# Half-precision operands for the gate, relative-bias and sum-of-squares matmuls, with a new order for the lead-in instructions

A Trainium2 kernel in Tile, reviewed for correctness before it was run.

## The reference

~~~python
import math
import jax, jax.numpy as jnp
from jax import lax
import numpy as np
D_MODEL = 1024
BATCH = 1
SEQ = 512
DEPTH = 2
N_A_LAYERS = DEPTH // 2
N_B_LAYERS = DEPTH - N_A_LAYERS
N_HEADS = 16
HEAD_DIM = 64
N_KV_GROUPS = 4
HEADS_PER_GROUP = N_HEADS // N_KV_GROUPS
D_FF = 4 * D_MODEL
CONV_WIDTH = 3
CMP_BLOCK = 32
CMP_STRIDE = 16
SEL_BLOCK = 64
SEL_TOP_N = 16
WINDOW = 512
PHI_HIDDEN = 256
N_BUCKETS = 32
MAX_DISTANCE = 128
Q_BLOCK = 128
EPS = 1e-6
NEG_INF = -1e30
FORCED_SCORE = 1e9
kernel_name = "yoco_shortconv_nsa_hybrid"
def rms_norm(x, g):
    xf = x.astype(jnp.float32)
    y = xf * lax.rsqrt(jnp.mean(xf * xf, axis=-1, keepdims=True) + EPS)
    return (y * g.astype(jnp.float32)).astype(x.dtype)
def t5_bucket(dist):
    dist = jnp.maximum(dist, 0)
    max_exact = N_BUCKETS // 2
    logd = jnp.log(jnp.maximum(dist, 1).astype(jnp.float32) / max_exact)
    large = max_exact + (logd / math.log(MAX_DISTANCE / max_exact)
                         * (N_BUCKETS - max_exact)).astype(jnp.int32)
    large = jnp.minimum(large, N_BUCKETS - 1)
    return jnp.where(dist < max_exact, dist, large)
def short_conv_mixer(h, w_in, conv_w, w_out):
    S = h.shape[1]
    b_gate, c_gate, u = jnp.split(h @ w_in, 3, axis=-1)
    v = c_gate * u
    vp = jnp.pad(v, ((0, 0), (CONV_WIDTH - 1, 0), (0, 0)))
    conv = sum(conv_w[k] * vp[:, k:k + S] for k in range(CONV_WIDTH))
    return (b_gate * conv) @ w_out
def squared_relu_mlp(h, w1, w2):
    return jnp.square(jax.nn.relu(h @ w1)) @ w2
def compress_blocks(t, pe, w1, w2):
    B, S, G, dh = t.shape
    chunks = t.reshape(B, S // CMP_STRIDE, CMP_STRIDE, G, dh)
    blocks = jnp.concatenate([chunks[:, :-1], chunks[:, 1:]], axis=2)
    blocks = blocks + pe[None, None, :, None, :]
    n_cmp = blocks.shape[1]
    flat = jnp.moveaxis(blocks, 2, 3).reshape(B, n_cmp, G, CMP_BLOCK * dh)
    return jax.nn.silu(flat @ w1) @ w2
def nsa_shared_kv(h, w_kv, cmp_pe_k, cmp_pe_v, phi_k_w1, phi_k_w2, phi_v_w1, phi_v_w2):
    B, S, _ = h.shape
    kv = (h @ w_kv).reshape(B, S, 6, N_KV_GROUPS, HEAD_DIM)
    k_raw, v_raw = kv[:, :, 0], kv[:, :, 1]
    k_sel, v_sel = kv[:, :, 2], kv[:, :, 3]
    k_win, v_win = kv[:, :, 4], kv[:, :, 5]
    k_cmp = compress_blocks(k_raw, cmp_pe_k, phi_k_w1, phi_k_w2)
    v_cmp = compress_blocks(v_raw, cmp_pe_v, phi_v_w1, phi_v_w2)
    return (k_cmp, v_cmp, k_sel, v_sel, k_win, v_win)
def nsa_attention(q, gates, k_cmp, v_cmp, k_sel, v_sel, k_win, v_win, rel_bias):
    B, S, G, Hg, dh = q.shape
    n_cmp = k_cmp.shape[1]
    n_selb = S // SEL_BLOCK
    top_n = min(SEL_TOP_N, n_selb)
    n_qb = S // Q_BLOCK
    bias_g = rel_bias.reshape(N_BUCKETS, G, Hg)
    cmp_end = jnp.arange(n_cmp) * CMP_STRIDE + CMP_BLOCK - 1
    ratio = SEL_BLOCK // CMP_STRIDE
    span = CMP_BLOCK // CMP_STRIDE
    offs = (jnp.arange(ratio)[:, None] - jnp.arange(span)[None, :]).reshape(-1)
    map_idx = ratio * jnp.arange(n_selb)[:, None] + offs[None, :]
    map_ok = (map_idx >= 0) & (map_idx < n_cmp)
    map_idx = jnp.clip(map_idx, 0, n_cmp - 1)
    k_sel_bg = jnp.transpose(k_sel.reshape(B, n_selb, SEL_BLOCK, G, dh), (0, 3, 1, 2, 4))
    v_sel_bg = jnp.transpose(v_sel.reshape(B, n_selb, SEL_BLOCK, G, dh), (0, 3, 1, 2, 4))
    k_win_p = jnp.pad(k_win, ((0, 0), (WINDOW, 0), (0, 0), (0, 0)))
    v_win_p = jnp.pad(v_win, ((0, 0), (WINDOW, 0), (0, 0), (0, 0)))
    b_ix = jnp.arange(B)[:, None, None, None]
    g_ix = jnp.arange(G)[None, None, :, None]
    jb = jnp.arange(n_selb)
    def one_block(qb):
        t0 = qb * Q_BLOCK
        qt = lax.dynamic_slice_in_dim(q, t0, Q_BLOCK, axis=1)
        gt = lax.dynamic_slice_in_dim(gates, t0, Q_BLOCK, axis=1)
        pos = t0 + jnp.arange(Q_BLOCK)
        d_c = pos[:, None] - cmp_end[None, :]
        valid_c = d_c >= 0
        bias_c = jnp.transpose(bias_g[t5_bucket(d_c)], (0, 2, 3, 1)).astype(jnp.float32)
        logit_c = jnp.einsum('bqghd,bngd->bqghn', qt, k_cmp).astype(jnp.float32) + bias_c[None]
        logit_c = jnp.where(valid_c[None, :, None, None, :], logit_c, NEG_INF)
        has_any = jnp.any(valid_c, axis=-1).astype(jnp.float32)
        p_c = jax.nn.softmax(logit_c, axis=-1) * has_any[None, :, None, None, None]
        o_c = jnp.einsum('bqghn,bngd->bqghd', p_c.astype(v_cmp.dtype), v_cmp)
        imp = p_c.sum(axis=3)
        imp_s = jnp.sum(jnp.where(map_ok, jnp.take(imp, map_idx, axis=-1), 0.0), axis=-1)
        cb = pos // SEL_BLOCK
        forced = (jb[None, :] == 0) | (jb[None, :] == cb[:, None]) | (jb[None, :] == cb[:, None] - 1)
        future = jb[None, :] > cb[:, None]
        score = jnp.where(forced[None, :, None, :], FORCED_SCORE, imp_s)
        score = jnp.where(future[None, :, None, :], NEG_INF, score)
        top_s, top_idx = lax.top_k(score, top_n)
        blk_ok = top_s > NEG_INF * 0.5
        ks = k_sel_bg[b_ix, g_ix, top_idx].reshape(B, Q_BLOCK, G, top_n * SEL_BLOCK, dh)
        vs = v_sel_bg[b_ix, g_ix, top_idx].reshape(B, Q_BLOCK, G, top_n * SEL_BLOCK, dh)
        kpos = (top_idx[..., None] * SEL_BLOCK + jnp.arange(SEL_BLOCK)).reshape(B, Q_BLOCK, G, -1)
        blk_ok_k = jnp.repeat(blk_ok, SEL_BLOCK, axis=-1)
        d_s = pos[None, :, None, None] - kpos
        valid_s = blk_ok_k & (d_s >= 0)
        bias_s = jnp.transpose(bias_g[t5_bucket(d_s), g_ix], (0, 1, 2, 4, 3)).astype(jnp.float32)
        logit_s = jnp.einsum('bqghd,bqgkd->bqghk', qt, ks).astype(jnp.float32) + bias_s
        logit_s = jnp.where(valid_s[:, :, :, None, :], logit_s, NEG_INF)
        p_s = jax.nn.softmax(logit_s, axis=-1)
        o_s = jnp.einsum('bqghk,bqgkd->bqghd', p_s.astype(vs.dtype), vs)
        kw = lax.dynamic_slice_in_dim(k_win_p, t0, Q_BLOCK + WINDOW, axis=1)
        vw = lax.dynamic_slice_in_dim(v_win_p, t0, Q_BLOCK + WINDOW, axis=1)
        wpos = t0 - WINDOW + jnp.arange(Q_BLOCK + WINDOW)
        d_w = pos[:, None] - wpos[None, :]
        valid_w = (d_w >= 0) & (d_w < WINDOW) & (wpos[None, :] >= 0)
        bias_w = jnp.transpose(bias_g[t5_bucket(d_w)], (0, 2, 3, 1)).astype(jnp.float32)
        logit_w = jnp.einsum('bqghd,bkgd->bqghk', qt, kw).astype(jnp.float32) + bias_w[None]
        logit_w = jnp.where(valid_w[None, :, None, None, :], logit_w, NEG_INF)
        p_w = jax.nn.softmax(logit_w, axis=-1)
        o_w = jnp.einsum('bqghk,bkgd->bqghd', p_w.astype(vw.dtype), vw)
        o = gt[..., 0:1] * o_c + gt[..., 1:2] * o_s + gt[..., 2:3] * o_w
        return o.astype(q.dtype)
    o = lax.map(one_block, jnp.arange(n_qb))
    return jnp.moveaxis(o, 0, 1).reshape(B, S, G, Hg, dh)
def nsa_mixer(h, w_qg, w_o, shared, rel_bias):
    B, S, _ = h.shape
    qg = h @ w_qg
    q = qg[..., :N_HEADS * HEAD_DIM].reshape(B, S, N_KV_GROUPS, HEADS_PER_GROUP, HEAD_DIM)
    q = q * (HEAD_DIM ** -0.5)
    gates = jax.nn.sigmoid(qg[..., N_HEADS * HEAD_DIM:].astype(jnp.float32))
    gates = gates.reshape(B, S, N_KV_GROUPS, HEADS_PER_GROUP, 3)
    k_cmp, v_cmp, k_sel, v_sel, k_win, v_win = shared
    o = nsa_attention(q, gates, k_cmp, v_cmp, k_sel, v_sel, k_win, v_win, rel_bias)
    return o.reshape(B, S, N_HEADS * HEAD_DIM) @ w_o
def setup_inputs(seed: int = 0) -> dict:
    key = jax.random.key(seed)
    ks = jax.random.split(key, 22)
    f32 = jnp.float32
    D, H, G, dh = D_MODEL, N_HEADS, N_KV_GROUPS, HEAD_DIM
    def nrm(k, shape, scale):
        return jax.random.normal(k, shape, f32) * scale
    return {
        "x": nrm(ks[0], (BATCH, SEQ, D), 1.0),
        "rel_bias": nrm(ks[1], (N_BUCKETS, H), 0.5),
        "norm_mix": 1.0 + nrm(ks[2], (DEPTH, D), 0.1),
        "norm_mlp": 1.0 + nrm(ks[3], (DEPTH, D), 0.1),
        "mlp_w1": nrm(ks[4], (DEPTH, D, D_FF), D ** -0.5),
        "mlp_w2": nrm(ks[5], (DEPTH, D_FF, D), 0.5 * D_FF ** -0.5),
        "a_w_in": nrm(ks[6], (N_A_LAYERS, D, 3 * D), D ** -0.5),
        "a_conv_w": nrm(ks[7], (N_A_LAYERS, CONV_WIDTH, D), CONV_WIDTH ** -0.5),
        "a_w_out": nrm(ks[8], (N_A_LAYERS, D, D), D ** -0.5),
        "kv_norm": 1.0 + nrm(ks[9], (D,), 0.1),
        "w_kv": nrm(ks[10], (D, 6 * G * dh), D ** -0.5),
        "cmp_pe_k": nrm(ks[11], (CMP_BLOCK, dh), 0.1),
        "cmp_pe_v": nrm(ks[12], (CMP_BLOCK, dh), 0.1),
        "phi_k_w1": nrm(ks[13], (CMP_BLOCK * dh, PHI_HIDDEN), (CMP_BLOCK * dh) ** -0.5),
        "phi_k_w2": nrm(ks[14], (PHI_HIDDEN, dh), PHI_HIDDEN ** -0.5),
        "phi_v_w1": nrm(ks[15], (CMP_BLOCK * dh, PHI_HIDDEN), (CMP_BLOCK * dh) ** -0.5),
        "phi_v_w2": nrm(ks[16], (PHI_HIDDEN, dh), PHI_HIDDEN ** -0.5),
        "b_w_qg": nrm(ks[17], (N_B_LAYERS, D, H * dh + 3 * H), D ** -0.5),
        "b_w_o": nrm(ks[18], (N_B_LAYERS, H * dh, D), (H * dh) ** -0.5),
        "final_norm": 1.0 + nrm(ks[19], (D,), 0.1),
    }
def reference(x, rel_bias, norm_mix, norm_mlp, mlp_w1, mlp_w2, a_w_in, a_conv_w, a_w_out,
              kv_norm, w_kv, cmp_pe_k, cmp_pe_v, phi_k_w1, phi_k_w2, phi_v_w1, phi_v_w2,
              b_w_qg, b_w_o, final_norm):
    shared = None
    for layer in range(DEPTH):
        h = rms_norm(x, norm_mix[layer])
        if layer < N_A_LAYERS:
            x = x + short_conv_mixer(h, a_w_in[layer], a_conv_w[layer], a_w_out[layer])
        else:
            i = layer - N_A_LAYERS
            x = x + nsa_mixer(h, b_w_qg[i], b_w_o[i], shared, rel_bias)
        x = x + squared_relu_mlp(rms_norm(x, norm_mlp[layer]), mlp_w1[layer], mlp_w2[layer])
        if layer == N_A_LAYERS - 1:
            shared = nsa_shared_kv(rms_norm(x, kv_norm), w_kv, cmp_pe_k, cmp_pe_v,
                                   phi_k_w1, phi_k_w2, phi_v_w1, phi_v_w2)
    return rms_norm(x, final_norm)
_drawn_inputs = setup_inputs
def setup_inputs(seed=0):
    import zlib
    import numpy as np
    out = dict(_drawn_inputs(seed))
    spreads = {}
    factors = {'kv_norm': 3.348, 'cmp_pe_k': 8.0, 'cmp_pe_v': 3.63}
    for name, (base, spread) in spreads.items():
        noise = np.random.default_rng([zlib.crc32(name.encode()), seed]).standard_normal(out[name].shape)
        drawn = base * np.exp(spread * noise) if base else spread * noise
        out[name] = __import__('jax').numpy.asarray(drawn.astype(out[name].dtype))
    for name, factor in factors.items():
        out[name] = (out[name] * factor).astype(out[name].dtype)
    return out
~~~

## The kernel before

This version passed the check below.

Parts that the change does not touch are left out, as marked.

~~~python
import math
from contextlib import nullcontext, ExitStack
import numpy as np
import concourse.bass as bass
import concourse.tile as tile
from concourse import mybir
from concourse._compat import with_exitstack
F32 = mybir.dt.float32
F16 = mybir.dt.float16
AF = mybir.ActivationFunctionType
OP = mybir.AluOpType
PSUM = bass.MemoryType.PSUM
DRAM = bass.MemoryType.DRAM
S, D, F, H, G, DH = 512, 1024, 4096, 16, 4, 64
EPS = 1e-6
SW = 256.0
SW2 = 1024.0
SX = 4.0
SY = 16.0
SR = 16.0
SQ = 64.0
SK = 4.0
SP = 1024.0
SV = 16.0
SO = 16.0
SL = SQ * SK
NEG = -1e30 * SL
PAD = 143
EXT = PAD + S
TW = 528
RS = 34
def onehot_buckets():
    dist = np.arange(S).astype(np.int32)
    logd = np.log(np.maximum(dist, 1).astype(np.float32) / np.float32(16))
    large = 16 + (logd / np.float32(math.log(128 / 16)) * np.float32(16)).astype(np.int32)
# ... lines 36 to 38 left out
def body(ctx, tc, x, rel_bias, norm_mix, norm_mlp, mlp_w1, mlp_w2, a_w_in, a_conv_w, a_w_out,
# ... lines 40 to 42 left out
    PE, ACT, DVE, POOL = nc.tensor, nc.scalar, nc.vector, nc.gpsimd
    pool = lambda name, **k: tc.tile_pool(name=name, bufs=1, **k)
    const = ctx.enter_context(pool("const"))
    wpool = ctx.enter_context(pool("weights"))
    work = ctx.enter_context(pool("work"))
    psum = ctx.enter_context(pool("psum", space=PSUM))
    dram = ctx.enter_context(pool("dram", space=DRAM))
    turn = [0]
    def bank(tag, shape=(128, 512)):
        n = {"a": 2, "b": 2, "c": 2, "d": 1, "e": 1}[tag]
        return psum.tile(list(shape), F32, name=tag, bufs=n)
    def acc():
        turn[0] += 1
        return bank("aabbcc"[turn[0] % 6])
    pieces = []
    def cols(w, c0, n, scale, k0=0, kn=8):
        pieces.append((w[k0 * 128:(k0 + kn) * 128, c0:c0 + n].rearrange("(c p) n -> p c n", p=128),
                       (kn, n), scale))
    def up_pair(w, m):
        v = w.rearrange("(c p) (j m n) -> p c j m n", p=128, j=2, n=128)
        for k in (0, 4):
            pieces.append((v[:, k:k + 4, :, m, :], (4, 256), SW))
    def down_blocks(w, p, half):
        v = w.rearrange("(j c p) n -> c p j n", j=2, p=128)
        for c in range(8 * half, 8 * half + 8, 2):
            pieces.append(([v[c + k, :, :, p * 256:(p + 1) * 256] for k in range(2)], None, SW2))
    def mlp_pieces(layer):
        for half in range(2):
            for p in range(8 * half, 8 * half + 8):
                up_pair(mlp_w1[layer], p)
            for p in range(4):
                down_blocks(mlp_w2[layer], p, half)
    def block(w, c0, scale=SW, k0=0, kn=8):
        for k in range(k0, k0 + kn, 4):
            cols(w, c0, 256, scale, k, 4)
    def blocks(w, c0, scale):
        v = w.rearrange("(c j p) n -> c p j n", j=2, p=128)
        for c in range(0, 4, 2):
            pieces.append(([v[c + k, :, :, c0:c0 + 256] for k in range(2)], None, scale))
    BY_SEVEN = ((2, 2), (3, 0), (3, 2))
    v = a_w_in[0].rearrange("(c p) (s n) -> c p s n", p=128, s=3)
    for c in range(8):
        pieces.append((v[c, :, :, 0:256], (3, 256), SW))
    for p in range(1, 4):
        for i, part in enumerate((1, 2, 0)):
            (blocks if (p, i) in BY_SEVEN else block)(a_w_in[0], part * D + p * 256, SW)
    for p in range(4):
        block(a_w_out[0], p * 256)
    mlp_pieces(0)
    for part in (2, 4):
        block(w_kv, part * 256)
    block(b_w_qg[0], 0)
    for part in (3, 5):
        block(w_kv, part * 256)
    cols(b_w_qg[0], 1024, 48, SW)
    whole = len(pieces)
    block(w_kv, 0)
    block(b_w_qg[0], 256)
    for k in (0, 8):
        block(phi_k_w1, 0, SW, k, 4)
        cols(w_kv, 256, 256, SW, k // 2, 4)
        block(phi_k_w1, 0, SW, k + 4, 4)
    cols(phi_k_w2, 0, 64, SW, 0, 2)
    block(b_w_qg[0], 512)
# ... lines 107 to 109 left out
    for g in range(0, 4, 2):
        for p in range(4):
            cols(b_w_o[0], p * 256, 256, SW, 2 * g, 4)
    up_b = len(pieces)
    mlp_pieces(1)
    behind_up = {up_b + 16 + k: up_b + 4 + k for k in range(3)}
    loads, lows = {}, [None]
    NS, NW, AHEAD, PIECE = 3, 4, 2, 1024
# ... lines 118 to 123 left out
    def token_sums(z):
        DVE.tensor_tensor(z[:, 4:7:2], z[:, 0:3:2], z[:, 1::-1], op=OP.subtract)
        for o, x, y in ((5, 2, 4), (7, 3, 5)):
            DVE.tensor_tensor(z[:, o], z[:, x], z[:, y], op=OP.subtract)
    PRODUCTS = ((1, 1), (3, 3), (5, 5), (6, 6), (4, 4), (7, 2), (2, 7))
    LATE = (1, 5, 6)
    PARTS = (1, 2, 0)
    staged, ready = {}, {}
    fine = [iter(())]
    pos = {"dma": 0, "cv": 0, "use": 0}
    def blocked(i):
        return pieces[i][1] is None
    def load_piece():
# ... lines 137 to 140 left out
        if shape is None:
            t = wk[0].tile([128, PIECE2], F32, name="wst2", bufs=NS2[0])
            up = loads.get(behind_up.get(i))
            for k, u in enumerate(src):
                with tc.issue_after(up.ins) if up else nullcontext():
                    nc.sync.dma_start(t[:, k * PIECE:k * PIECE + 512].rearrange("p (j n) -> p j n", j=2), u)
        else:
            t = wpool.tile([128, PIECE], F32, name="wst", bufs=NS)
            a, n = shape
            v = t[:, :a * n].rearrange("p (a n) -> p a n", a=a)
            if i == 0:
                for part in PARTS:
                    nc.sync.dma_start(v[:, part], src[:, part])
            elif len(src.shape) == 4:
                v = v.rearrange("p a (j n) -> p a j n", j=2)
                for j in range(2):
# ... lines 157 to 161 left out
    def convert_piece(step=1024):
        i = pos["cv"]
        if i >= len(pieces):
            return
        _, shape, sc = pieces[i]
        t = staged.pop(i)
        pos["cv"] += 1
        if shape is None:
            b = t.rearrange("p (k b n) -> p k b n", k=2, n=128)
            with tc.issue_after((lows[0] if i == len(pieces) - 1 else root_op[0]).ins):
                block_sums(b)
            hi, lo = (wk[0].tile([128, 2, 7, 128], F16, name=n, bufs=NW2[0]) for n in ("whi2", "wlo2"))
            ACT.activation(hi, b[:, :, 1:], AF.Copy, scale=sc)
            lows[0] = DVE.scalar_tensor_tensor(lo, b[:, :, 1:], sc, hi, op0=OP.mult, op1=OP.subtract)
            ready[i] = (hi, lo)
            yield
        else:
            a, n = shape
            hi = wpool.tile([128, PIECE], F16, name="whi", bufs=NW)
            lo = wpool.tile([128, PIECE], F16, name="wlo", bufs=NW)
            at = [(s, min(s + step, a * n)) for s in range(0, a * n, step)]
            if i == 0:
                at = [(part * n, part * n + n) for part in PARTS]
            for s, e in at:
                w = t[:, s:e]
                ACT.activation(hi[:, s:e], w, AF.Copy, scale=sc)
                DVE.scalar_tensor_tensor(lo[:, s:e], w, sc, hi[:, s:e], op0=OP.mult, op1=OP.subtract)
                yield
            r = lambda w: w[:, :a * n].rearrange("p (a n) -> p a n", a=a)
            ready[i] = (r(hi), r(lo))
        while pos["dma"] < len(pieces):
            like = [j for j in range(pos["cv"], pos["dma"]) if blocked(j) == blocked(pos["dma"])]
            if len(like) >= (NS2[0] if blocked(pos["dma"]) else NS):
                break
            load_piece()
    def next_piece():
        i = pos["use"]
        pos["use"] += 1
        drain(fine[0])
        while i not in ready:
            drain(convert_piece())
        return ready.pop(i)
    def ahead():
        while pos["cv"] < len(pieces) and pos["cv"] < pos["use"] + (AHEAD2[0] if blocked(pos["cv"]) else AHEAD):
            yield from convert_piece()
    def drain(gen):
        for _ in gen:
            pass
    first = tc.tile_pool(name="first", bufs=1)
    wk = [first.__enter__()]
    ones = const.tile([128, 1], F32, name="ones")
    DVE.memset(ones, 1.0)
    zero = const.tile([128, 1], F32, name="zero")
    DVE.memset(zero, 0.0)
    eps = const.tile([128, 1], F32, name="eps")
    DVE.memset(eps, EPS)
    idle = wk[0].tile([128, S], F16, name="idle")
    DVE.memset(idle, 0.0)
    def keep_busy(n):
        for _ in range(n):
            PE.matmul(bank("c"), idle[:, 0:128], idle, start=True, stop=True)
    keep_busy(7)
    ident = const.tile([128, 128], F32, name="ident")
    mix_in = wk[0].tile([16, 128], F32, name="mix_in")
    nc.scalar.dma_start(mix_in, norm_mix.rearrange("l (c p) -> (l c) p", p=128))
    nc.scalar.dma_start(ident, ident_c)
    warm = const.tile([128, 1], F32, name="warm")
    ACT.activation(warm, ones, AF.Square)
    vec_in = wk[0].tile([48, 128], F32, name="vec_in")
    for r0, ap in ((0, norm_mlp.rearrange("l (c p) -> (l c) p", p=128)),
# ... lines 232 to 234 left out
    xt4 = wk[0].tile([128, 4, D], F32, name="xt")
# ... lines 236 to 247 left out
    onehot = wk[0].tile([32, S], F32, name="onehot")
    nc.gpsimd.dma_start(onehot, onehot_c)
    relb = wk[0].tile([32, H], F32, name="relb")
    nc.gpsimd.dma_start(relb, rel_bias)
    pe_in = wk[0].tile([32, 2, 64], F32, name="pe_in")
    nc.gpsimd.dma_start(pe_in[:, 0], cmp_pe_k)
    nc.gpsimd.dma_start(pe_in[:, 1], cmp_pe_v)
    X = const.tile([128, 8, S], F32, name="X")
    vec = const.tile([128, 64], F32, name="vec")
# ... lines 257 to 265 left out
    def new_split(p, name, bufs=1):
        return tuple(p.tile([128, 8, S], F16, name=name + e, bufs=bufs) for e in "hl")
    def split_gain(dst, c, src, gname):
        g = vec[:, gain[gname] + c:gain[gname] + c + 1]
        hi = ACT.activation(dst[0][:, c], src, AF.Copy, scale=g)
        DVE.scalar_tensor_tensor(dst[1][:, c], src, g, dst[0][:, c], op0=OP.mult, op1=OP.subtract)
        return hi
    root_op, root_sqrt, root_a = [None], [None], [None]
    def rstd_of(ss):
        n = ss.shape[1]
        r = work.tile([128, n], F32, name="rs_r", bufs=2)
        root_sqrt[0] = ACT.activation(r, ss, AF.Sqrt, bias=eps, scale=1.0 / D)
        a = work.tile([128, n], F32, name="rs_a", bufs=2)
        root_a[0] = DVE.tensor_scalar(a, ss, -0.5 / D, -0.5 * EPS, op0=OP.mult, op1=OP.add)
        DVE.reciprocal(r, r)
        t = work.tile([128, n], F32, name="rs_t", bufs=2)
        DVE.tensor_tensor(t, r, r, op=OP.mult)
        DVE.tensor_tensor(t, t, a, op=OP.mult)
        root_op[0] = DVE.scalar_tensor_tensor(r, t, 1.5, r, op0=OP.add, op1=OP.mult)
        return r
    def broadcast_rows(r):
        p = bank("e")
        for t in range(4):
            PE.transpose(p[:, t * 128:(t + 1) * 128], r[:, t:t + 1].to_broadcast([128, 128]), ident)
        return p
    def row_tile(p, scale):
        t = work.tile([128, S], F32, name="rb", bufs=3)
        ACT.activation(t, p, AF.Copy, scale=scale)
        return t
    class SumSq:
        def __init__(self):
            self.acc = work.tile([128, S], F32, name="ssacc", bufs=1)
            self.n = 0
        def add(self, src):
            if self.n == 0:
                ACT.activation(self.acc, src, AF.Square)
            else:
                q = work.tile([128, S], F32, name="sq", bufs=1)
                ACT.activation(q, src, AF.Square)
                DVE.tensor_tensor(self.acc, self.acc, q, op=OP.add)
            self.n += 1
        def rstd(self):
            p = bank("d")
            for t in range(4):
                PE.matmul(p[:, t:t + 1], self.acc[:, t * 128:(t + 1) * 128], ones, start=True, stop=True)
            self.r = rstd_of(p[:, 0:4])
    def mm3(ps, w, xs, start, stop, **k):
        PE.matmul(ps, w[0], xs[0], start=start, stop=False, **k)
        PE.matmul(ps, w[0], xs[1], start=False, stop=False, **k)
        return PE.matmul(ps, w[1], xs[0], start=False, stop=stop, **k)
    def pair(xs, ps, kn=8, mid=None):
        for c in range(kn):
            if c % 4 == 0:
                if c:
                    drain(ahead())
                w = next_piece()
            if mid and c in mid:
                mid[c]()
            for m in range(2):
                mm3(ps[m], [u[:, c % 4, m * 128:(m + 1) * 128] for u in w], [u[:, c] for u in xs],
                    c == 0, c == kn - 1)
    def ftile(name, bufs=2, n=S):
        return wk[0].tile([128, n], F32, name=name, bufs=bufs)
    def split_to(hi, lo, src, scale=1.0):
        ACT.activation(hi, src, AF.Copy, scale=scale)
        if scale == 1.0:
            DVE.tensor_tensor(lo, src, hi, op=OP.subtract)
        else:
            DVE.scalar_tensor_tensor(lo, src, scale, hi, op0=OP.mult, op1=OP.subtract)
    xs = new_split(wk[0], "x0")
    def x_chunk(c):
        p = bank("de"[c % 2])
        for t in range(4):
            last = PE.transpose(p[:, t * 128:(t + 1) * 128], xt[t][:, c * 128:(c + 1) * 128], ident)
        if c == 0:
            with tc.issue_after(last.ins):
                keep_busy(5)
        hi = split_gain(xs, c, p, "mix0")
        DVE.tensor_copy(X[:, c], p)
        return hi
    def x_squares():
        ss0 = work.tile([128, 4], F32, name="ss0")
        for t in range(4):
            junk = wk[0].tile([128, D], F32, name="junk", bufs=1)
# ... lines 350 to 353 left out
    def form_sums(c):
        if not sums:
            t = wk[0].tile([128, 2, 4, 4, 256], F16, name="xt")
            sums.extend((t[:, 0], t[:, 1]))
        z = wk[0].tile([128, 8, 256], F32, name="xz", bufs=1)
# ... lines 359 to 367 left out
    def pair7(banks):
# ... lines 369 to 385 left out
        wv = wk[0].tile([128, 2, 256], F32, name="cv_w", bufs=1)
        out = wk[0].tile([128, 2, S], F32, name="cv_c", bufs=2)
        DVE.scalar_tensor_tensor(wv[:, 1], P6, -1.0, p1, op0=OP.mult, op1=OP.add)
        DVE.tensor_tensor(wv[:, 0], P7, wv[:, 1], op=OP.add)
        DVE.tensor_tensor(out[:, 0, n2], P5, wv[:, 0], op=OP.subtract)
        DVE.tensor_tensor(out[:, 0, n1], P4, wv[:, 0], op=OP.subtract)
        def second():
            DVE.tensor_tensor(out[:, 1, n1], P2, p1, op=OP.add)
# ... lines 394 to 396 left out
    for p in range(4):
        pc, pu, pb = [], [], []
        if p == 0:
            for dst in (pc, pu, pb):
                dst += [acc(), acc()]
            def first_pairs(dst, w, c):
                part = 1 if dst is pc else 2 if dst is pu else 0
                for m in range(2):
                    mm = mm3(dst[m], [u[:, part, m * 128:(m + 1) * 128] for u in w], [u[:, c] for u in xs],
                             c == 0, c == 7)
                return mm
            cv = convert_piece()
            with tc.issue_after(first_vec.ins):
                next(cv)
            hi = [x_chunk(0)]
            with tc.issue_after(hi[0].ins):
                drain(cv)
            for c in range(6):
                w = next_piece()
                if c == 0:
                    load_x(6, 8)
                if c == 3:
                    later_vectors()
                for dst in (pc, pu, pb):
                    mm = first_pairs(dst, w, c)
                    if c == 0 and dst is pc:
                        with tc.issue_after(mm.ins):
                            hi.append(x_chunk(1))
                with tc.issue_after(hi[c + 1].ins):
                    drain(ahead())
                hi.append(x_chunk(c + 2))
            with tc.issue_after(hi[5].ins):
                ss0 = x_squares()
            with tc.issue_after(hi[7].ins):
                r0 = rstd_of(ss0)
            ws = [next_piece(), next_piece()]
        if p == 1:
            ext = wk[0].tile([H, EXT], F32, name="ext")
            POOL.memset(ext[:, 0:PAD], NEG)
            pe_ = bank("e")
            PE.matmul(pe_[0:H, :], relb, onehot, start=True, stop=True)
            ACT.activation(ext[:, PAD:], pe_[0:H, :], AF.Copy, scale=SL)
            ext_d = dram.tile([H, EXT], F32, name="ext_d")
            nc.scalar.dma_start(ext_d, ext)
            pet = const.tile([64, 2, 32], F32, name="pet")
            pp = bank("e")
            for i in range(2):
                PE.transpose(pp[0:64, i * 32:(i + 1) * 32], pe_in[:, i], ident[0:32, 0:32])
            ACT.activation(pet.rearrange("p a b -> p (a b)"), pp[0:64, 0:64], AF.Copy)
        for i, dst in enumerate((pc, pu, pb)):
            if (p, i) in BY_SEVEN:
                dst2, second = pair7([acc(), acc()] + ([bank("d"), bank("e")] if i else [acc(), acc()]))
                dst += dst2
            elif p:
                dst += [acc(), acc()]
                pair(xs, dst)
            else:
                for k in range(2):
                    mm = first_pairs(dst, ws[k], 6 + k)
                    if i == k == 0:
                        with tc.issue_after(mm.ins):
                            pr = broadcast_rows(r0)
                        rby = row_tile(pr, SY / (SW * SX))
                        rb2 = ftile("rb2", 1)
                        DVE.tensor_tensor(rb2, rby, rby, op=OP.mult)
            drain(ahead())
            for m in range(2):
                ch = 2 * p + m
                if dst is pc:
                    if m == 0:
                        tmps = []
                    t = ftile("cv_t", 2)
                    if m == 1 and (p, i) in BY_SEVEN:
                        second()
                    DVE.scalar_tensor_tensor(t, pc[m], 1.0 / (SY * SY), rb2, op0=OP.mult, op1=OP.mult)
                    tmps.append(t)
                elif dst is pu:
                    if m == 0:
                        convs = []
# ... lines 476 to 479 left out
                    o = ftile("cv_o", 2)
                    ACT.activation(o, v[:, 0:S], AF.Copy, scale=cw[0])
                    for k in (1, 2):
                        DVE.scalar_tensor_tensor(o, v[:, k:k + S], cw[k], o, op0=OP.mult, op1=OP.add)
                    convs.append(o)
                else:
                    b = ftile("cv_b", 2)
                    if m == 1 and (p, i) in BY_SEVEN:
                        second()
                    DVE.tensor_tensor(b, pb[m], rby, op=OP.mult)
                    DVE.tensor_tensor(b, b, convs[m], op=OP.mult)
                    split_to(ys[0][:, ch], ys[1][:, ch], b)
            if 3 <= 3 * p + i < 7:
                form_sums(3 * p + i - 3)
    def residual_in(ps, ch, scale):
        DVE.scalar_tensor_tensor(X[:, ch], ps, scale, X[:, ch], op0=OP.mult, op1=OP.add)
    xs = new_split(work, "xs")
    ss = SumSq()
    for p in range(4):
        po = [acc(), acc()]
        pair(ys, po)
        if p < 3:
            drain(ahead())
        for m in range(2):
            residual_in(po[m], 2 * p + m, 1.0 / (SY * SW))
            ss.add(X[:, 2 * p + m])
        for m in range(2):
            split_gain(xs, 2 * p + m, X[:, 2 * p + m], "mlp0")
        drain(ahead())
    first.__exit__(None, None, None)
    NS2[0], NW2[0], AHEAD2[0] = 3, 4, 3
    def mlp_up(xs, ss, rh, half, rb):
        turn[0] = 1
        def root_rows():
            nonlocal rb
            rb = row_tile(broadcast_rows(ss.r), math.sqrt(SR) / (SW * SX))
        def put_relu(p, ph):
            t = wk[0].tile([128, 2, S], F32, name="ml_t", bufs=1)
            for m in range(2):
                DVE.scalar_tensor_tensor(t[:, m], ph[m], 0.0, rb, op0=OP.max, op1=OP.mult)
            z = wk[0].tile([128, 8, 256], F32, name="ml_z", bufs=2)
            ACT.activation(z[:, 0:4].rearrange("p (m k) n -> p m (k n)", m=2), t, AF.Square)
            token_sums(z)
            ACT.activation(rh[0][:, p], z[:, 1:8], AF.Copy)
            DVE.tensor_tensor(rh[1][:, p], z[:, 1:8], rh[0][:, p], op=OP.subtract)
        held = None
        for p in range(8):
            ph = [acc(), acc()]
            mid = {0: {6: ss.rstd}, 1: {2: root_rows}}.get(p) if half == 0 else None
            pair(xs, ph, mid=mid)
            drain(ahead())
            if p == 0 and half == 0:
                held = ph
                continue
            if held:
                put_relu(0, held)
                held = None
            put_relu(p, ph)
        return rb
    copied = [None]
    def combine(p, acc7, done):
        sc = 1.0 / (SR * SW2)
        P1, P2, P6, P7, P5, P3, P4 = acc7
        X1, X2 = X[:, 2 * p + 1], X[:, 2 * p]
        n1, n2 = slice(256, 512), slice(0, 256)
        def stt(o, ps, y, c=sc):
            DVE.scalar_tensor_tensor(o, ps, c, y, op0=OP.mult, op1=OP.add)
        p1 = wk[0].tile([128, 256], F32, name="dn_p", bufs=1)
        copied[0] = ACT.activation(p1, P1, AF.Copy, scale=sc)
        wv = wk[0].tile([128, 2, 256], F32, name="dn_w", bufs=1)
        stt(wv[:, 1], P6, p1, -sc)
        stt(wv[:, 0], P7, wv[:, 1])
        yield
        stt(X1[:, n1], P2, X1[:, n1])
        DVE.tensor_tensor(X1[:, n1], X1[:, n1], p1, op=OP.add)
        stt(X2[:, n1], P4, X2[:, n1])
        DVE.tensor_tensor(X2[:, n1], X2[:, n1], wv[:, 0], op=OP.subtract)
        yield
        stt(wv, P5[:, None, :].to_broadcast([128, 2, 256]), wv, -sc)
        DVE.tensor_tensor(X2[:, n2], X2[:, n2], wv[:, 0], op=OP.subtract)
        stt(X1[:, n2], P3, X1[:, n2])
        DVE.tensor_tensor(X1[:, n2], X1[:, n2], wv[:, 1], op=OP.add)
        yield
        if done:
            yield from done(p)
    def mlp_down(rh, done, mid=None, last=None):
        post = iter(())
        for p in range(4):
# ... lines 568 to 619 left out
    def first_half(hp, xs, ss):
        rh = tuple(hp.tile([128, 8, 7, 256], F16, name=n) for n in ("rh", "rl"))
# ... lines 622 to 638 left out
    with pool("attn") as ap:
# ... lines 640 to 643 left out
        KD = ap.tile([128, 2, 2, G, S], F16, name="KD")
        VT = ap.tile([128, 4, 2, 512], F16, name="VT")
        GT = ap.tile([128, 4, 48], F32, name="GT")
        KC = ap.tile([128, 2, G, 32], F16, name="KC")
        VC = ap.tile([128, 2, G, 4, 64], F16, name="VC")
        Qs, later = {}, []
        weighted, added = [None], [None]
        TG, TC = {}, {}
        any_ = const.tile([128, 1], F32, name="any")
# ... lines 653 to 656 left out
        def load_T(g, h=0, n=4, behind=None):
            if h == 0:
                TG[g] = ap.tile([128, 4, TW], F32, name="T", bufs=2)
# ... lines 660 to 663 left out
        def copy_Tc(g, behind=None):
            if g % 2 == 0:
                TC[g // 2] = ap.tile([128, 2, 4, 32], F32, name="Tc", bufs=2)
            with tc.issue_after(behind.ins) if behind else nullcontext():
                (POOL if behind else DVE).tensor_copy(TC[g // 2][:, g % 2], TG[g][:, :, 0:512:16])
        load_T(0)
        copy_Tc(0)
        rbk = rbq = rtok = rbs = None
        by_stride = lambda a: a.rearrange("p (b r) -> p r b", r=16)
        def rows_after_first():
            nonlocal rbk, rbq, rtok, rbs
            r = ss.r
            pr = broadcast_rows(r)
            rbk = row_tile(pr, SK / (SW * SX))
            rbq = row_tile(pr, SQ / 8.0 / (SW * SX))
            rbs = work.tile([128, S], F32, name="rb", bufs=3)
            ACT.activation(rbs.rearrange("p (r b) -> p r b", r=16), by_stride(pr), AF.Copy, scale=SK / (SW * SX))
            rtok = ap.tile([128, 2, 4], F32, name="rtok")
            DVE.tensor_scalar(rtok[:, 0], r, SV / (SW * SX), None, op0=OP.mult)
            DVE.tensor_scalar(rtok[:, 1], r, 1.0 / (SW * SX), None, op0=OP.mult)
        def scaled(ps, rb):
            t = ftile("at_s", 3)
            DVE.tensor_tensor(t, ps, rb, op=OP.mult)
            return t
        lead_in = [True]
        def abank():
            return acc() if lead_in[0] else bank("a")
        def gated_pair(xs, mid=None):
            po = [abank(), abank()]
            for half in range(2):
                w = next_piece()
                cv = ahead_fine()
                for c in range(4):
                    if mid and (half, c) == (1, 1):
                        mid()
                    for m in range(2):
                        k = 4 * half + c
                        mm3(po[m], [u[:, c, m * 128:(m + 1) * 128] for u in w], [u[:, k] for u in xs],
                            k == 0, k == 7)
                        next(cv, None)
                        yield 0.65
                drain(cv)
            return po
        def ahead_fine():
            drain(fine[0])
            def convert():
                while pos["cv"] < min(pos["use"] + AHEAD, len(pieces)):
                    yield from convert_piece(512 if pos["cv"] < whole else 1024)
            fine[0] = convert()
            return fine[0]
        def keys(br):
            po = yield from gated_pair(xkv, ss.rstd if rbk is None else None)
            if rbk is None:
                rows_after_first()
            for m in range(2):
                t = scaled(po[m], rbk)
                for s in range(2):
                    g, r = 2 * m + s, slice(64 * s, 64 * s + 64)
                    o = slice(64 - 64 * s, 128 - 64 * s)
                    ACT.activation(KD[r, br, 0, g], t[r], AF.Copy)
                    ACT.activation(KD[o, br, 0, g], t[r], AF.Copy)
                    DVE.tensor_tensor(KD[r, br, 1, g], t[r], KD[r, br, 0, g], op=OP.subtract)
                    DVE.tensor_tensor(KD[o, br, 1, g], t[r], KD[r, br, 0, g], op=OP.subtract)
                yield
        def values(br):
# ... lines 729 to 732 left out
            for t in range(4):
                for c in range(8):
                    lx = [u[:, c, t * 128:(t + 1) * 128] for u in xkv]
                    w = ws[c // 4]
                    PE.matmul(ps[t], lx[0], w[0][:, c % 4], start=c == 0, stop=False)
                    PE.matmul(ps[t], lx[0], w[1][:, c % 4], start=False, stop=False)
                    PE.matmul(ps[t], lx[1], w[0][:, c % 4], start=False, stop=c == 7)
                    next(cv, None)
                    yield 0.33
            drain(cv)
            for t in range(4):
                hi = VT[:, t, 0, br * 256:br * 256 + 256]
                lo = VT[:, t, 1, br * 256:br * 256 + 256]
                ACT.activation(hi, ps[t], AF.Copy, scale=rtok[:, 0, t:t + 1])
                DVE.scalar_tensor_tensor(lo, ps[t], rtok[:, 0, t:t + 1], hi, op0=OP.mult, op1=OP.subtract)
            yield
        def gates():
            w = next_piece()
            pg = abank()
            for t in range(4):
                for c in range(8):
                    lx = [u[:, c, t * 128:(t + 1) * 128] for u in xq]
                    o = pg[:, t * 48:(t + 1) * 48]
                    PE.matmul(o, lx[0], w[0][:, c], start=c == 0, stop=False)
                    PE.matmul(o, lx[0], w[1][:, c], start=False, stop=False)
                    PE.matmul(o, lx[1], w[0][:, c], start=False, stop=c == 7)
                yield
            for t in range(4):
                ACT.activation(GT[:, t], pg[:, t * 48:(t + 1) * 48], AF.Sigmoid, bias=zero, scale=rtok[:, 1, t:t + 1])
            DVE.tensor_scalar(GT, GT, SO / (SP * SV), None, op0=OP.mult)
            gc = GT[:, 0].rearrange("p (h b) -> p h b", b=3)[:, :, 0]
            DVE.tensor_scalar(gc, gc, any_, None, op0=OP.mult)
            yield
        def queries(g):
            po = yield from gated_pair(xq)
            while g == 3 and "cmp0" not in done:
                yield "wait"
            q = ap.tile([128, 4, S], F16, name="Q", bufs=3)
            t = ap.tile([128, 2, S], F32, name="q_t", bufs=1)
            Qs[g] = q
            def head(h):
                m, s = h // 2, h % 2
                r, o = slice(64 * s, 64 * s + 64), slice(64 - 64 * s, 128 - 64 * s)
                ACT.activation(q[r, h], t[r, m], AF.Copy)
                POOL.tensor_tensor(q[o, h], t[r, m], q[r, h], op=OP.subtract)
                done.add(f"q{g}.{h}")
            def two_heads(m, hl):
                ACT.activation(hl[:, 2 * m], t[:, m], AF.Copy)
                (POOL if g == 3 else DVE).tensor_tensor(hl[:, 2 * m + 1], t[:, m], hl[:, 2 * m], op=OP.subtract)
            def put_heads(hl):
                for s in range(2):
# ... lines 784 to 792 left out
            else:
                hl = ap.tile([128, 4, 16 * RS], F16, name="kr_hl", bufs=1)[:, :, 0:S]
                for m in range(2):
                    later.append(lambda m=m: two_heads(m, hl))
                later.append(lambda: put_heads(hl))
            yield
        def raw(which):
            po = yield from gated_pair(xkv)
            kr = ap.tile([128, 2, 8, S], F16, name="big", bufs=1).rearrange("p i g n -> p i (g n)")
            kr = kr[:, :, 0:4 * 16 * RS].rearrange("p i (g n) -> p i g n", g=4)
            t2 = ap.tile([128, 2, S], F32, name="q_t", bufs=1)
            hl4 = ap.tile([128, 4, 16 * RS], F16, name="kr_hl", bufs=1)
# ... lines 805 to 822 left out
        def phi(which):
# ... lines 824 to 840 left out
            hs = ap.tile([128, 2, 2, G, 32], F16, name="phi_h", bufs=1)
            DVE.memset(hs[:, :, :, :, 31:32], 0.0)
            for m in range(2):
                bias = ap.tile([128, 2], F32, name="phi_b", bufs=2)
                ACT.activation(bias[:, 0:1], ph[m][:, 32:33], AF.Copy)
                ACT.activation(bias[:, 1:2], ph[m][:, 32:33], AF.Copy, scale=0.5 / (SW * SK))
                t = ap.tile([128, G, 31], F32, name="phi_t", bufs=2)
# ... lines 848 to 855 left out
            if which == 0:
                pk = bank("e")
                w2 = [ap.tile([128, 2, 2, 64], F16, name=f"phi_w2{i}") for i in range(2)]
# ... lines 859 to 866 left out
            else:
                pv = bank("e")
                hd = ap.tile([128, 4, 16 * RS], F16, name="kr_hl", bufs=1)[:, :, 0:S].rearrange(
# ... lines 870 to 880 left out
                vs = ap.tile([128, 4, S], F16, name="q_t", bufs=1)[:, 0:2, 0:256]
# ... lines 882 to 938 left out
        def add_parts(g, n, qb, src, scale):
            if (g // 2, qb) not in og:
                og[g // 2, qb] = ap.tile([128, 2, 256], F32, name="o", bufs=6)
# ... lines 942 to 952 left out
            t = ap.tile([128, 512], F32, name="o_t", bufs=1)[:, 0:nb * nh * 64].rearrange(
# ... lines 954 to 960 left out
        def finish(g, n, qb, tag="c"):
            nonlocal ot
            if ot is None:
                o16 = ap.tile([128, 2, 8, S], F16, name="big", bufs=1)
# ... lines 965 to 977 left out
        class Full:
# ... lines 979 to 985 left out
            def st0(self):
                g, qb, br, nk = self.g, self.qb, self.br, self.nk
                if (self.g, self.qb) not in keep:
                    keep[self.g, self.qb] = [None, ap.tile([128, 8], F32, name="l", bufs=3)]
# ... lines 990 to 997 left out
                mn = ap.tile([128, 4], F32, name="at_m", bufs=3)
# ... lines 999 to 1006 left out
            def st1(self):
                if self.heads[-1] == 3 and self.br == 1:
                    k = keep[self.g, self.qb]
                    k.append(ap.tile([128, 8], F32, name="rl", bufs=3))
# ... lines 1011 to 1017 left out
                self.pt = [ap.tile([128, S], F16, name=n, bufs=3)[:, :self.w] for n in ("at_ph", "at_pl")]
# ... lines 1019 to 1044 left out
        class Cmp:
# ... lines 1046 to 1050 left out
            def st0(self):
# ... lines 1052 to 1065 left out
                mx = ap.tile([128, 8], F32, name="c_m", bufs=2)
# ... lines 1067 to 1073 left out
                self.l = ap.tile([128, 8], F32, name="c_l", bufs=4)
                DVE.tensor_reduce(self.l, self.p[:, :, :n], axis=mybir.AxisListType.X, op=OP.add)
            def st1(self):
# ... lines 1077 to 1083 left out
                self.pt = [ap.tile([128, S], F16, name=n, bufs=3)[:, 0:256] for n in ("at_ph", "at_pl")]
# ... lines 1085 to 1179 left out
    with pool("hidden_b") as hp:
        wk[0] = hp
        rh = first_half(hp, xs, ss)
        xsh, xsl = (work.tile([128, 2, D], F32, name=n) for n in ("xsh", "xsl"))
        xt = [(xsh, xsl)[t // 2][:, t % 2] for t in range(4)]
        fng = [work.tile([128, S], F32, name="rb", bufs=3) for _ in range(2)]
# ... lines 1186 to 1188 left out
        ssf = work.tile([128, 4, 4], F32, name="ssf")
        sc = 1.0 / (SR * SW2)
        ident_s = hp.tile([128, 128], F32, name="ident_s")
        POOL.tensor_scalar(ident_s, ident, 1.0 / sc, None, op0=OP.mult)
        last_gain = hp.tile([128, 256], F32, name="last_gain")
# ... lines 1194 to 1196 left out
        def square(v, t, k, scale=1.0):
            junk = hp.tile([128, 2, S], F32, name="ml_t", bufs=1)[:, 0, 0:v.shape[1]]
# ... lines 1199 to 1217 left out
        def root(t, n=1):
            sst = work.tile([128, n], F32, name="sst", bufs=2)
            DVE.tensor_reduce(sst, ssf[:, t:t + n], axis=mybir.AxisListType.X, op=OP.add)
            return rstd_of(sst)
        def last_b(acc7, product, turned):
            P1, P2, P6, P7, P5, P3, P4 = acc7
            X1, X2 = X[:, 7], X[:, 6]
            n1, n2 = slice(256, 512), slice(0, 256)
            def stt(o, ps, y, c=sc):
                DVE.scalar_tensor_tensor(o, ps, c, y, op0=OP.mult, op1=OP.add)
            def turn(ps, m, t, start=False, stop=False, **k):
                x = X[:, 6 + m, t * 128:(t + 1) * 128]
                return PE.matmul(ps, x, ident_s, start=start, stop=stop, **k)
# ... lines 1231 to 1240 left out
            p1 = hp.tile([128, 256], F32, name="dn_p", bufs=1)
            wv = hp.tile([128, 2, 256], F32, name="dn_w", bufs=1)
# ... lines 1243 to 1300 left out
_INS = ["x", "rel_bias", "norm_mix", "norm_mlp", "mlp_w1", "mlp_w2", "a_w_in", "a_conv_w", "a_w_out",
        "kv_norm", "w_kv", "cmp_pe_k", "cmp_pe_v", "phi_k_w1", "phi_k_w2", "phi_v_w1", "phi_v_w2",
        "b_w_qg", "b_w_o", "final_norm"]
_OUTS = [((1, 512, 1024), "float32")]
def kernel(**inputs):
# ... lines 1306 to 1312 left out
    for name in _INS + list(consts):
# ... lines 1314 to 1316 left out
        args.append(nc.dram_tensor(key, a.shape, _mybir.dt.from_np(a.dtype), kind="ExternalInput").ap())
    for i, (shape, dt) in enumerate(_OUTS):
        args.append(nc.dram_tensor(f"out_{i}_dram", shape, getattr(_mybir.dt, dt), kind="ExternalOutput").ap())
# ... lines 1320 to 1324 left out
~~~

## The change

The change removes the small fp32 matmuls of the sum of squares and the bias table, and shortens the gate projection. The sum of squares is cut into three exact bf16 pieces taken from the high halves of fp32 words, and the bias table is split into an fp16 high and low part against an fp16 one-hot. The gate weights keep their high and low halves side by side, so one 96-column matmul covers two products and the halves are added after PSUM. Several x chunks, root computations and weight conversions are also moved or ordered with `issue_after`, so that the tensor engine waits less on the first norm.

~~~diff
--- before.py
+++ after.py
@@ -6,8 +6,9 @@
 from concourse import mybir
 from concourse._compat import with_exitstack
 F32 = mybir.dt.float32
 F16 = mybir.dt.float16
+BF16 = mybir.dt.bfloat16
 AF = mybir.ActivationFunctionType
 OP = mybir.AluOpType
 PSUM = bass.MemoryType.PSUM
 DRAM = bass.MemoryType.DRAM
@@ -22,8 +23,9 @@
 SK = 4.0
 SP = 1024.0
 SV = 16.0
 SO = 16.0
+SB = 16.0
 SL = SQ * SK
 NEG = -1e30 * SL
 PAD = 143
 EXT = PAD + S
@@ -93,8 +95,9 @@
         block(w_kv, part * 256)
     block(b_w_qg[0], 0)
     for part in (3, 5):
         block(w_kv, part * 256)
+    gate_at = len(pieces)
     cols(b_w_qg[0], 1024, 48, SW)
     whole = len(pieces)
     block(w_kv, 0)
     block(b_w_qg[0], 256)
@@ -177,8 +180,15 @@
             yield
         else:
             a, n = shape
             hi = wpool.tile([128, PIECE], F16, name="whi", bufs=NW)
+            if i == gate_at:
+                r = hi[:, :2 * a * n].rearrange("p (a i n) -> p a i n", a=a, i=2)
+                split_to(r[:, :, 0], r[:, :, 1], t[:, :a * n].rearrange("p (a n) -> p a n", a=a), sc)
+                ready[i] = r
+                yield
+                load_more()
+                return
             lo = wpool.tile([128, PIECE], F16, name="wlo", bufs=NW)
             at = [(s, min(s + step, a * n)) for s in range(0, a * n, step)]
             if i == 0:
                 at = [(part * n, part * n + n) for part in PARTS]
@@ -188,8 +198,10 @@
                 DVE.scalar_tensor_tensor(lo[:, s:e], w, sc, hi[:, s:e], op0=OP.mult, op1=OP.subtract)
                 yield
             r = lambda w: w[:, :a * n].rearrange("p (a n) -> p a n", a=a)
             ready[i] = (r(hi), r(lo))
+        load_more()
+    def load_more():
         while pos["dma"] < len(pieces):
             like = [j for j in range(pos["cv"], pos["dma"]) if blocked(j) == blocked(pos["dma"])]
             if len(like) >= (NS2[0] if blocked(pos["dma"]) else NS):
                 break
@@ -210,8 +222,10 @@
     first = tc.tile_pool(name="first", bufs=1)
     wk = [first.__enter__()]
     ones = const.tile([128, 1], F32, name="ones")
     DVE.memset(ones, 1.0)
+    ones16 = const.tile([128, 1], BF16, name="ones16")
+    DVE.memset(ones16, 1.0)
     zero = const.tile([128, 1], F32, name="zero")
     DVE.memset(zero, 0.0)
     eps = const.tile([128, 1], F32, name="eps")
     DVE.memset(eps, EPS)
@@ -304,11 +318,16 @@
                 ACT.activation(q, src, AF.Square)
                 DVE.tensor_tensor(self.acc, self.acc, q, op=OP.add)
             self.n += 1
         def rstd(self):
+            top = lambda u: u.bitcast(BF16)[:, 1::2]
+            part = [self.acc, work.tile([128, S], F32, name="sq", bufs=1), work.tile([128, S], F32, name="rb", bufs=3)]
+            for u, v in zip(part, part[1:]):
+                DVE.tensor_tensor(v, u, top(u), op=OP.subtract)
             p = bank("d")
             for t in range(4):
-                PE.matmul(p[:, t:t + 1], self.acc[:, t * 128:(t + 1) * 128], ones, start=True, stop=True)
+                for i, u in enumerate(part):
+                    PE.matmul(p[:, t:t + 1], top(u)[:, t * 128:(t + 1) * 128], ones16, start=i == 0, stop=i == 2)
             self.r = rstd_of(p[:, 0:4])
     def mm3(ps, w, xs, start, stop, **k):
         PE.matmul(ps, w[0], xs[0], start=start, stop=False, **k)
         PE.matmul(ps, w[0], xs[1], start=False, stop=False, **k)
@@ -418,29 +437,35 @@
                 if c == 3:
                     later_vectors()
                 for dst in (pc, pu, pb):
                     mm = first_pairs(dst, w, c)
-                    if c == 0 and dst is pc:
+                    if c in (0, 1, 5) and dst is pc:
                         with tc.issue_after(mm.ins):
-                            hi.append(x_chunk(1))
+                            hi.append(x_chunk({0: 1, 1: 2, 5: 7}[c]))
                 with tc.issue_after(hi[c + 1].ins):
                     drain(ahead())
-                hi.append(x_chunk(c + 2))
+                if 0 < c < 5:
+                    hi.append(x_chunk(c + 2))
             with tc.issue_after(hi[5].ins):
                 ss0 = x_squares()
             with tc.issue_after(hi[7].ins):
                 r0 = rstd_of(ss0)
             ws = [next_piece(), next_piece()]
         if p == 1:
             ext = wk[0].tile([H, EXT], F32, name="ext")
+            onehot16 = wk[0].tile([32, S], F16, name="onehot16")
+            POOL.tensor_copy(onehot16, onehot)
+            relb16 = wk[0].tile([32, 2, H], F16, name="relb16")
+            split_to(relb16[:, 0], relb16[:, 1], relb, SB)
             POOL.memset(ext[:, 0:PAD], NEG)
             pe_ = bank("e")
-            PE.matmul(pe_[0:H, :], relb, onehot, start=True, stop=True)
-            ACT.activation(ext[:, PAD:], pe_[0:H, :], AF.Copy, scale=SL)
+            for i in range(2):
+                PE.matmul(pe_[0:H, :], relb16[:, i], onehot16, start=i == 0, stop=i == 1)
+            ACT.activation(ext[:, PAD:], pe_[0:H, :], AF.Copy, scale=SL / SB)
             ext_d = dram.tile([H, EXT], F32, name="ext_d")
             nc.scalar.dma_start(ext_d, ext)
             pet = const.tile([64, 2, 32], F32, name="pet")
-            pp = bank("e")
+            pp = bank("d")
             for i in range(2):
                 PE.transpose(pp[0:64, i * 32:(i + 1) * 32], pe_in[:, i], ident[0:32, 0:32])
             ACT.activation(pet.rearrange("p a b -> p (a b)"), pp[0:64, 0:64], AF.Copy)
         for i, dst in enumerate((pc, pu, pb)):
@@ -452,15 +477,16 @@
                 pair(xs, dst)
             else:
                 for k in range(2):
                     mm = first_pairs(dst, ws[k], 6 + k)
-                    if i == k == 0:
+                    if i == 0 and k == 1:
                         with tc.issue_after(mm.ins):
                             pr = broadcast_rows(r0)
                         rby = row_tile(pr, SY / (SW * SX))
                         rb2 = ftile("rb2", 1)
                         DVE.tensor_tensor(rb2, rby, rby, op=OP.mult)
-            drain(ahead())
+            with tc.issue_after(root_op[0].ins), tc.issue_after(root_sqrt[0].ins):
+                drain(ahead())
             for m in range(2):
                 ch = 2 * p + m
                 if dst is pc:
                     if m == 0:
@@ -489,9 +515,10 @@
                     DVE.tensor_tensor(b, pb[m], rby, op=OP.mult)
                     DVE.tensor_tensor(b, b, convs[m], op=OP.mult)
                     split_to(ys[0][:, ch], ys[1][:, ch], b)
             if 3 <= 3 * p + i < 7:
-                form_sums(3 * p + i - 3)
+                with tc.issue_after(root_op[0].ins):
+                    form_sums(3 * p + i - 3)
     def residual_in(ps, ch, scale):
         DVE.scalar_tensor_tensor(X[:, ch], ps, scale, X[:, ch], op0=OP.mult, op1=OP.add)
     xs = new_split(work, "xs")
     ss = SumSq()
@@ -524,9 +551,9 @@
             DVE.tensor_tensor(rh[1][:, p], z[:, 1:8], rh[0][:, p], op=OP.subtract)
         held = None
         for p in range(8):
             ph = [acc(), acc()]
-            mid = {0: {6: ss.rstd}, 1: {2: root_rows}}.get(p) if half == 0 else None
+            mid = {0: {7: ss.rstd}, 1: {4: root_rows}}.get(p) if half == 0 else None
             pair(xs, ph, mid=mid)
             drain(ahead())
             if p == 0 and half == 0:
                 held = ph
@@ -693,9 +720,9 @@
             for half in range(2):
                 w = next_piece()
                 cv = ahead_fine()
                 for c in range(4):
-                    if mid and (half, c) == (1, 1):
+                    if mid and (half, c) == (1, 2):
                         mid()
                     for m in range(2):
                         k = 4 * half + c
                         mm3(po[m], [u[:, c, m * 128:(m + 1) * 128] for u in w], [u[:, k] for u in xs],
@@ -749,17 +776,19 @@
         def gates():
             w = next_piece()
             pg = abank()
             for t in range(4):
+                o = pg[:, t * 96:(t + 1) * 96]
                 for c in range(8):
                     lx = [u[:, c, t * 128:(t + 1) * 128] for u in xq]
-                    o = pg[:, t * 48:(t + 1) * 48]
-                    PE.matmul(o, lx[0], w[0][:, c], start=c == 0, stop=False)
-                    PE.matmul(o, lx[0], w[1][:, c], start=False, stop=False)
-                    PE.matmul(o, lx[1], w[0][:, c], start=False, stop=c == 7)
+                    PE.matmul(o, lx[0], w[:, c].rearrange("p i n -> p (i n)"), start=c == 0, stop=c == 7)
+                    PE.matmul(o[:, 0:48], lx[1], w[:, c, 0], start=False, stop=c == 7, skip_group_check=True)
                 yield
+            sides = pg[:, 0:384].rearrange("p (t i n) -> p t i n", t=4, i=2)
+            ACT.activation(GT, sides[:, :, 1], AF.Copy)
+            DVE.tensor_tensor(GT, sides[:, :, 0], GT, op=OP.add)
             for t in range(4):
-                ACT.activation(GT[:, t], pg[:, t * 48:(t + 1) * 48], AF.Sigmoid, bias=zero, scale=rtok[:, 1, t:t + 1])
+                ACT.activation(GT[:, t], GT[:, t], AF.Sigmoid, bias=zero, scale=rtok[:, 1, t:t + 1])
             DVE.tensor_scalar(GT, GT, SO / (SP * SV), None, op0=OP.mult)
             gc = GT[:, 0].rearrange("p (h b) -> p h b", b=3)[:, :, 0]
             DVE.tensor_scalar(gc, gc, any_, None, op0=OP.mult)
             yield
~~~

## The check

The check is the build for the chip, then a run in the instruction-level simulator with its race detector on. The run must end, and the outputs must be finite and agree with the reference within bounds. The ways it can end:

A. it passes
B. a data race: two accesses to the same memory (SBUF, PSUM or DRAM) that nothing orders, a PSUM bank conflict among them
C. a semaphore race: a wait that different increments can meet, or an increment or clear that is not ordered with a wait and can change what the wait sees
D. deadlock or hang: instructions wait on each other for ever, whether the build finds the cycle, the simulator stops, or the run times out
E. NaN or inf turns up in an output or on the way
F. wrong values: finite, but they differ from the reference by more than the check allows
G. a read of memory that was never written or still holds another tile's data, or an access out of bounds
H. the build refuses the kernel: no space, an operand or instruction that the hardware rules do not allow, or a check of the builder such as low-precision accumulation
I. the chip stops the program with an error

## The review, before the run

**Sum of squares, `SumSq.rstd` (least trusted).** `top(u)` reads the odd bf16 elements of an fp32 tile, which are the high halves. `v = u - top(u)` is exact. Three steps of 8 significant bits cover all 24, and each product with `ones16` is exact, so nothing is lost.

All four columns of `bank("d")` lie in one bank. Each column is now a three-matmul group opened by `start=i == 0`, and that start clears the written-bits of the whole bank. The Trainium skill, page "PSUM — Partial Sum Buffer", says such a clear makes another open group overwrite its partial sum.

Column 1's first matmul is ready before column 0's second, which waits for DVE. A reorder there would be fatal. All twelve write one PSUM tile in one bank, and same-bank accesses to one tile are kept in traced order. Each group therefore closes at `i == 2` before the next start. The build must also accept a size-changing `bitcast` on a tile and the step-2 slice; the kernel already uses stepped slices such as `z[:, 4:7:2]`.

**Slots of `sq` and `rb`.** `sq` has one buffer; its earlier users are the `add` calls, all traced before. The order of `rb` tiles is:
- `rby`
- MLP 0 remainder and rows
- kv remainder, `rbk`, `rbq`, `rbs`
- MLP 1 remainder and rows
- two `fng`

With three slots, `rbs` waits only for the kv remainder, whose last readers are the `rstd` matmuls. The second `fng` waits only for the MLP 1 remainder. The tiles alive together at the end are MLP 1 rows and two `fng`, which is three. No cycle.

**Gate piece.** `2*a*n` is 768, within `PIECE` = 1024. `split_to` writes `r[:, :, 0]` and then `r[:, :, 1]`, both [128, 8, 48]. Only `gates()` consumes this index, and it treats `w` as one AP. The early `return` still reaches `load_more()`. Skipping `wlo` merely leaves one tile out of that tag.

**Gate matmuls.** Four times 96 is 384 of 512 columns. Columns 0:48 get hi·hi and lo·hi; columns 48:96 get hi·lo. The start covers all 96 columns, so the narrow matmul finds its bits set. The narrow one at `c == 7` comes after the wide stop, and `skip_group_check=True` covers that. ACT copies side 1 to `GT`, then DVE adds side 0 with one PSUM input. DVE needs ACT's result, so the two reads of the bank are ordered. Sigmoid then applies the same `rtok` scale.

**Bias table.** Scaled by 16 and split to fp16, multiplied by an exact 0/1 one-hot, undone by `SL / SB`. `onehot16` and `relb16` are fully written before use. Moving `pp` to bank `d` takes a bank whose earlier chunk has been evacuated.

**Chunk order.** The new code traces chunk 1 at c=0; 2 and 3 at c=1; 4, 5, 6 at c=2 to 4; and 7 at c=5. `hi[c + 1]` exists at each use, and `first_pairs` at c always finds chunk c traced. Banks `d` and `e` still alternate.

**Ordering edges.** `root_op[0]` and `root_sqrt[0]` are set by `rstd_of(ss0)` before any new use, and every edge points to an earlier instruction. The conversions behind them feed later pieces; pieces 6 and 7, held in `ws`, were converted earlier. With `NW` = 4, pieces 8 and 9 take the slots of 4 and 5. `block_sums` may get the same edge twice, which should be harmless.

**Moved `mid` calls.** `rstd` at c=7 of pair 0 precedes `root_rows` at c=4 of pair 1. `put_relu(0, held)` comes after that pair, so `rb` is set.

**Space.** The first pool grows by about 1.1 KiB, and constants by one padded word. SBUF looks tight, but a rough count leaves a few KiB. Hidden lines keep this from being certain.

Chances: A 0.79, B 0.02, C 0.01, D 0.04, E 0.01, F 0.04, G 0.01, H 0.07, I 0.01.

Forecast: A.

## The result

The version passed the check. It also gave the right result on a Trainium2 chip.

## Which parts matter

Each of these was run through the same check:

- the change without its part at lines 214 to 427 (from `zero = const.tile([128, 1], F32, name="zero")`) of the kernel before: passed the check
- the change without its part at lines 435 to 442 (from `POOL.memset(ext[:, 0:PAD], NEG)`) of the kernel before: passed the check
- the change without its part at lines 528 to 761 (from `mid = {0: {6: ss.rstd}, 1: {2: root_rows}}.get(p) if half == 0 else No`) of the kernel before: was refused by the build ("AssertionError: matmul contraction dimension (K) mismatch: lhsT has 128, rhs has 8 /   line 1348, in kernel: body(tc, *args) /   line 963, in body: drain(k)")

## Why

The pass settles that the build accepts every new operand form, the stepped `u.bitcast(BF16)[:, 1::2]` among them, and that no ordering edge closes a cycle. The reasons below are read from the code; the slips named are not run unless marked.

**Gate weights: producer and consumer change together.** The converter now stores one operand, `ready[i] = r`, of shape [128, 8, 2, 48]. `gates()` reads it as `w[:, c]` and `w[:, c, 0]`. The run without the part at lines 528 to 761 kept the old `w[0][:, c]`. On a single operand, `w[0]` picks one partition, the 8 becomes the leading dimension, and the build refused it with "lhsT has 128, rhs has 8". That part also holds the moved `mid` calls, but the message fits only the gate read.

**Gate accumulation.** Each `t` owns 96 columns, so four groups fill 384 of the bank's 512. The wide matmul at `c == 0` starts all 96, and the narrow one, `start=False`, adds only to columns 0:48. The loop over `t` is outside the loop over `c`, so one group's sums are complete before the next start clears the bank's written-bits. With `c` outside, later starts would make earlier groups overwrite.

**Adding the halves.** `ACT.activation(GT, sides[:, :, 1], AF.Copy)` moves one half to SBUF, and DVE then adds `sides[:, :, 0]` to `GT`. That data dependence orders the two engines' reads of the bank. A direct DVE add of both halves would break the rule on the Trainium skill's page "PSUM — Partial Sum Buffer" that VectorE takes at most one tensor input from PSUM: the second reads as zeros, so on a chip whichever half came second would vanish.

**Sum of squares.** The high half of an fp32 word is a bf16 with 8 significant bits. Subtracting it leaves at most 16 bits, then at most 8, so three pieces restore the word, leaving subnormals aside. Slicing from 0 instead of 1 would read low halves as numbers.

The pieces are the inner loop, `for i, u in enumerate(part)`, so each column finishes before the next column's start. With the loops exchanged, the start of column 3 would leave the written-bits of columns 0 to 2 clear, and those would keep only the second and third pieces. The run without the part at lines 214 to 427 restores the fp32 matmuls and the old chunk order, and it also passed, so neither form is needed for correctness.

**Bias table.** The scale `SB` is undone by `scale=SL / SB`; leaving `SL` would make every bias 16 times too large. The run without the part at lines 435 to 442 restores the fp32 form and `pp = bank("e")`, and it passed.

**Chunk order.** `hi` gains chunk 1 at c=0, chunks 2 and 3 at c=1, chunks 4 to 6 at c=2 to 4, and chunk 7 at c=5. Dropping 1 from `(0, 1, 5)` would make `hi[c + 1]` index past the list at c=1.

**Ordering edges.** `root_op[0]` and `root_sqrt[0]` are set by `rstd_of(ss0)`, traced before their new uses. Piece 6 is converted at c=4 and piece 7 at c=5, since `AHEAD` is 2, so the matmuls on `ws` do not wait for conversions held behind the root.

**Not settled.** The edges behind `root_op[0]` and `root_sqrt[0]` and the moved `mid` calls have no run of the change that passed without them. The new use of `rb` in `rstd` was left out only together with the rest of the part at lines 214 to 427. Nothing shown measures time.

## On a chip

The version also gave the right result on a Trainium2 chip, so the usual gap after a simulator pass is closed for the inputs of that run. Whether the new order saves time, and whether other inputs or timings behave the same, rests on nothing shown.

## The review in hindsight

The forecast was right. Two steps decided it. For the sums of squares, the review saw that `start=i == 0` clears the whole bank, asked whether column 1's first matmul could slip ahead of column 0's second, and closed that with "same-bank accesses to one tile are kept in traced order". For the gate, it checked that "Only `gates()` consumes this index, and it treats `w` as one AP". The run with the old `gates()` confirms that this match is essential.

The weakest step is space: "a rough count leaves a few KiB" gives no figures beyond the growth of about 1.1 KiB, so a reader cannot check it. The review admits that lines left out prevent certainty, and it kept 0.07 for a refusal by the build. The doubt about the size-changing `bitcast` could not be closed from the printed code; the build accepted it.

## What to carry to other kernels

When a change alters how a buffer is packed, check every reader of it: here the new packing with the old reader was refused at build. When several accumulation groups, each opened by its own start, share a PSUM bank, check that the loop which finishes one group is inside the loop over groups, because each start clears the written-bits of the whole bank on every 32-partition quadrant that its output touches. When two PSUM halves must be added on VectorE, move one to SBUF first, since on a chip a second PSUM tensor input reads as zeros with no error.
